# A change to a kernel

A Trainium2 kernel in Tile for eight cores. Each change is traced through the code before it is run; then its result is given, and at the end why.

## The inputs

From the reference program:

~~~python
D_MODEL = 1024
BATCH = 1
SEQ = 1024
DEPTH = 1
CHUNK = 64
D_MIX = D_MODEL
HEAD_DIM = 64
SGU_WIDTH = D_MIX // 4
SGU_HEADS = SGU_WIDTH // HEAD_DIM
SGU_BLOCK = 128
S5_WIDTH = D_MIX // 4
S5_GROUP = 16
S5_N_GROUPS = S5_WIDTH // S5_GROUP
S5_STATE = 64
S5_DT_MIN = 0.001
S5_DT_MAX = 0.1
ATTN_WIDTH = D_MIX // 2
ATTN_HEADS = ATTN_WIDTH // HEAD_DIM
BAND_CHUNKS = 9
BAND = BAND_CHUNKS * CHUNK
MAX_REL = 256
IN_COLS = 2 * SGU_WIDTH + S5_WIDTH + 3 * ATTN_WIDTH
OUT_NORM_GROUP = 64
N_EXPERT_GROUPS = 4
EXPERTS_PER_GROUP = 4
N_EXPERTS = N_EXPERT_GROUPS * EXPERTS_PER_GROUP
TOP_K = 2
D_EXPERT = D_MODEL // 4
EPS = 1e-6
NEG_INF = -1e30
kernel_name = "hybrid_chunk_causal_parallel_heads_hmoe"
~~~

The reference program's inputs, by name, type and shape, before any split over the cores:

~~~text
x: bfloat16 [1, 1024, 1024]
norm_mix: bfloat16 [1, 1024]
w_in: bfloat16 [1, 1024, 2304]
sgu_norm: bfloat16 [1, 256]
sgu_w: bfloat16 [1, 4, 128, 128]
sgu_b: bfloat16 [1, 4, 128]
s5_lambda_re: bfloat16 [1, 16, 64]
s5_lambda_im: bfloat16 [1, 16, 64]
s5_log_dt: bfloat16 [1, 16]
s5_b_re: bfloat16 [1, 16, 64, 16]
s5_b_im: bfloat16 [1, 16, 64, 16]
s5_c_re: bfloat16 [1, 16, 16, 64]
s5_c_im: bfloat16 [1, 16, 16, 64]
s5_d: bfloat16 [1, 256]
s5_glu_w: bfloat16 [1, 256, 256]
s5_glu_b: bfloat16 [1, 256]
q_norm: bfloat16 [1, 64]
k_norm: bfloat16 [1, 64]
rel_bias: bfloat16 [1, 8, 513]
out_norm: bfloat16 [1, 1024]
w_out: bfloat16 [1, 1024, 1024]
norm_ffn: bfloat16 [1, 1024]
router_group_w: bfloat16 [1, 1024, 4]
router_group_b: bfloat16 [1, 4]
router_expert_w: bfloat16 [1, 4, 1024, 4]
router_expert_b: bfloat16 [1, 4, 4]
w_gate: bfloat16 [1, 16, 1024, 256]
w_up: bfloat16 [1, 16, 1024, 256]
w_down: bfloat16 [1, 16, 256, 1024]
~~~

## The kernel

This version passes the check below. Parts that the changes do not touch are left out, as marked.

~~~python
import ml_dtypes
import numpy as np
import concourse.bass as bass
from concourse import mybir
from concourse.libnrt import CoreAddress, get_dma_mask_from_physical, logical_to_physical_core_id
DEBUG = False
G8 = [list(range(8))]
BF = mybir.dt.bfloat16
F16 = mybir.dt.float16
F32 = mybir.dt.float32
U32 = mybir.dt.uint32
A = mybir.AluOpType
ACT = mybir.ActivationFunctionType
X = mybir.AxisListType.X
EPS = 1e-6
def input_shard_spec():
    c8 = ("core_a", "core_b", "hbm")
    c4 = ("core_a", "core_b")
    s = {"rel_bias": (None, c8, None)}
    for k in ("s5_lambda_re", "s5_lambda_im"):
        s[k] = (None, c8, None)
    s["s5_log_dt"] = (None, c8)
# ... lines 23 to 28 left out
def _const_table():
    t = np.zeros((128, 1280), np.float32)
    i = np.arange(128)
    t[:, 0:128] = np.eye(128)
    t[:, 128:256] = np.eye(128)[::-1]
    t[:, 256:384] = (i[:, None] <= i[None, :])
    t[:, 384:640] = np.arange(256)[None, :]
    for e in range(4):
        t[e, 640 + 128 * e:640 + 128 * (e + 1)] = 1.0
    t[:, 1152:1156] = np.arange(4)[None, :] * 64.0 - 1.0
    t[:, 1156] = 1.0
    return t.astype(ml_dtypes.bfloat16)
def kernel(tc, ins, outs):
    nc = tc.nc
    out = outs[0]
    V, S, T, GP, SP = nc.vector, nc.scalar, nc.tensor, nc.gpsimd, nc.sync
    def dbg(name, ap, dtype=None):
        if DEBUG:
            d = nc.dram_tensor("dbg_" + name, list(ap.shape), dtype or ap.dtype)
            GP.dma_start(out=d[tuple(slice(None) for _ in ap.shape)], in_=ap)
    from contextlib import ExitStack
    with ExitStack() as es:
        E = mybir.EngineType
        es.enter_context(tc.manual_schedule(engines={E.SP, E.PE, E.DVE, E.Activation, E.Pool}))
        pool = es.enter_context(tc.tile_pool(name="sb", bufs=1))
        work = es.enter_context(tc.tile_pool(name="wk", bufs=2))
        psum = es.enter_context(tc.tile_pool(name="ps", bufs=1, space=bass.MemoryType.PSUM))
        def one(shape, dt, name="pone"):
            return psum.tile(shape, dt, name=name, tag="one", bufs=4)
        def big(shape, dt, name="pbig"):
            return psum.tile(shape, dt, name=name, tag="big", bufs=2)
        def sb(shape, dt, name, tag=None):
            return pool.tile(shape, dt, name=name, tag=tag or name)
        cst = sb([128, 1280], BF, "cst")
        ct = nc.inline_tensor(_const_table(), name="ctab")
        ident, J, UT, iota = cst[:, 0:128], cst[:, 128:256], cst[:, 256:384], cst[:, 384:640]
# ... lines 65 to 67 left out
        pid = SP.partition_id()
        xown = sb([128, 1024], BF, "xown")
        SP.dma_start(out=xown[:], in_=ins["x"][0, bass.ds(pid * 128, 128), :])
        S.dma_start(out=cst[:, 0:256], in_=ct[:, 0:256])
        S.dma_start(out=rows[0:8, :], in_=ins["norm_mix"][0].rearrange("(k p) -> k p", p=128))
        S.dma_start(out=rows[8:16, :], in_=ins["norm_ffn"][0].rearrange("(k p) -> k p", p=128))
        GP.dma_start(out=s5p[:, 0:1], in_=ins["s5_lambda_re"][0].rearrange("g p -> (g p)").unsqueeze(1))
        GP.dma_start(out=s5p[:, 1:2], in_=ins["s5_lambda_im"][0].rearrange("g p -> (g p)").unsqueeze(1))
        for g in range(2):
            GP.dma_start(out=s5p[64 * g:64 * g + 64, 2:3], in_=ins["s5_log_dt"][0, g:g + 1].partition_broadcast(64))
        erow = sb([1, 1024], BF, "erow", "uv")
        GP.dma_start(out=erow[:, 0:384], in_=ins["rel_bias"][0, 0:1, 129:513])
        w_in = ins["w_in"]
        wraw = sb([128, 8, 224], BF, "wraw")
# ... lines 82 to 84 left out
        def bcast_row(eng, name, ap, n):
            t = sb([128, n], BF, name)
            eng.dma_start(out=t[:], in_=ap.partition_broadcast(128))
            return t
# ... lines 89 to 96 left out
        def rsqrt_(ap):
            n = ap.free_size()
            GP.tensor_tensor(out=ap, in0=ap, in1=nhalf[:, 0:n].rearrange("p (a b) -> p a b", a=ap.shape[1])
                             if len(ap.shape) == 3 else nhalf[:, 0:n], op=A.pow)
# ... lines 101 to 105 left out
        xoT = xs[:, 0:1024].rearrange("p (k t) -> p k t", t=128)
# ... lines 107 to 110 left out
        S.activation(out=junk[:], in_=xown[:], func=ACT.Square, accum_out=xsf[:, 512:513])
        V.tensor_copy(out=xoT[:], in_=pt[:])
# ... lines 113 to 120 left out
        edram = nc.dram_tensor("edram", [1, 1024], BF)
        H = sb([128, 640], BF, "H")
        eap = edram[:, :]
        V.tensor_copy(out=erow[:, 384:1024], in_=erow[:, 383:384].broadcast_to([1, 640]))
        GP.dma_start(out=edram[:, :], in_=erow[:])
# ... lines 126 to 160 left out
        def ld(n):
            for _ in range(n):
                if loads:
                    dst, src = loads.pop(0)
                    SP.dma_start(out=dst, in_=src, allow_slow_non_contiguous=True)
        wout = sb([128, 8, 1024], BF, "wout")
# ... lines 167 to 179 left out
        for e in range(4):
            paced.append((wd[e][:], ins["w_down"][0, e].rearrange("(k p) f -> p k f", p=128)))
        def pace(eng, n=1):
            for _ in range(n):
                if paced:
                    dst, src = paced.pop(0)
                    eng.memset(dst[0:1, 0, 0:1], 0.0)
                    SP.dma_start(out=dst, in_=src)
# ... lines 188 to 190 left out
        V.tensor_copy(out=gT[:], in_=pg[:])
        xog = sb([128, 8, 128], F16, "xog", "late")
        PR = sb([128, 2, 9], F32, "PR")
        GP.memset(PR[:, 0, 0:1], 1.0)
        GP.memset(PR[:, 1, 0:1], 0.0)
        SE = sb([128, 2, 8, 2, 16], F32, "SE")
        OE = sb([128, 2, 9, 2, 16], F32, "OE")
        BE = sb([128, 2, 2, 16], F32, "BE")
        GP.memset(SE[:], 0.0)
        GP.memset(OE[:], 0.0)
        GP.memset(BE[:], 0.0)
        Z = [sb([128, 2, 192], F32, "Za"), sb([128, 2, 192], F32, "Zb")]
        GP.memset(Z[0][:, :, 0:64], 0.0)
        GP.memset(Z[1][:, :, 0:64], 0.0)
        TM = sb([128, 2, 4, 32], F32, "TM")
        GP.memset(TM[:], 0.0)
        Vt = sb([128, 8, 65], F16, "Vt")
        GP.memset(Vt[:, :, 64:65], 1.0)
        GP.tensor_tensor(out=xog[:], in0=xoT[:], in1=gT[:, 0:8].unsqueeze(2).broadcast_to([128, 8, 128]), op=A.mult)
        vown, rown = sb([128, 1], F32, "vown"), sb([128, 1], F32, "rown")
        GP.tensor_scalar(out=vown[:], in0=xsf[:, 512:513], scalar1=1.0 / 1024, scalar2=EPS, op0=A.mult, op1=A.add)
        GP.tensor_tensor(out=rown[:], in0=vown[:], in1=nhalf[:, 0:1], op=A.pow)
        vx = sb([128, 8], F32, "vx")
        rstd = sb([128, 8], F32, "rstd")
        GP.tensor_scalar(out=vx[:].unsqueeze(2), in0=xgf[:, :, 512:513], scalar1=1.0 / 1024, scalar2=EPS, op0=A.mult, op1=A.add)
        GP.tensor_tensor(out=rstd[:], in0=vx[:], in1=nhalf[:, 0:8], op=A.pow)
        pf = sb([128, 4], F32, "pf")
        V.tensor_copy(out=pf[:, 0:3], in_=s5p[:, 0:3])
        sc = sb([128, 24], F32, "sc")
        def c1(j):
            return sc[:, j:j + 1]
        RM = 12582912.0
        P1 = 6.28125
        P2 = float(2 * np.pi - 6.28125)
        LIM = 3.1415925
        S.activation(out=c1(0), in_=pf[:, 2:3], func=ACT.Exp)
        V.tensor_tensor(out=c1(1), in0=pf[:, 0:1], in1=c1(0), op=A.mult)
        whi = sb([128, 8, 224], F16, "whi")
        wlo = sb([128, 8, 128], BF, "wlo")
        for k in range(8):
            S.activation(out=whi[:, k, :], in_=wraw[:, k, :], func=ACT.Copy, scale=gT[:, k:k + 1])
        S.activation(out=c1(3), in_=c1(1), func=ACT.Exp)
        V.tensor_tensor(out=c1(4), in0=pf[:, 1:2], in1=c1(0), op=A.mult)
        V.tensor_scalar(out=c1(5), in0=c1(4), scalar1=float(np.pi / 2), scalar2=None, op0=A.add)
        V.tensor_scalar(out=sc[:, 13:15], in0=sc[:, 4:6], scalar1=float(1 / (2 * np.pi)), scalar2=RM, op0=A.mult, op1=A.add)
        V.tensor_scalar(out=sc[:, 13:15], in0=sc[:, 13:15], scalar1=-RM, scalar2=None, op0=A.add)
        V.scalar_tensor_tensor(out=sc[:, 4:6], in0=sc[:, 13:15], scalar=-P1, in1=sc[:, 4:6], op0=A.mult, op1=A.add)
        V.scalar_tensor_tensor(out=sc[:, 4:6], in0=sc[:, 13:15], scalar=-P2, in1=sc[:, 4:6], op0=A.mult, op1=A.add)
        V.tensor_scalar(out=sc[:, 4:6], in0=sc[:, 4:6], scalar1=-LIM, scalar2=LIM, op0=A.max, op1=A.min)
        S.activation(out=sc[:, 6:8], in_=sc[:, 4:6], func=ACT.Sin)
        for k in range(8):
            V.scalar_tensor_tensor(out=wlo[:, k, :], in0=wraw[:, k, 0:128], scalar=gT[:, k:k + 1],
                                   in1=whi[:, k, 0:128], op0=A.mult, op1=A.subtract)
        qkg = sb([128, 64], F32, "qkg")
        V.scalar_tensor_tensor(out=qkg[:], in0=qg[:], scalar=0.125, in1=kg[:], op0=A.mult, op1=A.mult)
        V.tensor_tensor(out=c1(9), in0=pf[:, 0:1], in1=pf[:, 0:1], op=A.mult)
        V.scalar_tensor_tensor(out=c1(9), in0=pf[:, 1:2], scalar=pf[:, 1:2], in1=c1(9), op0=A.mult, op1=A.add)
        V.reciprocal(out=c1(9), in_=c1(9))
        V.tensor_scalar(out=c1(10), in0=pf[:, 1:2], scalar1=-1.0, scalar2=None, op0=A.mult)
        id16 = sb([128, 128], F16, "id16")
        V.tensor_copy(out=id16[:], in_=ident)
        idf = sb([128, 128], F32, "idf")
        V.tensor_copy(out=idf[:], in_=ident)
        V.tensor_tensor(out=PR[:, 0, 1:2], in0=c1(7), in1=c1(3), op=A.mult)
        V.tensor_tensor(out=PR[:, 1, 1:2], in0=c1(6), in1=c1(3), op=A.mult)
        ctmp = sb([128, 2, 16], F32, "ctmp")
        def cmul(dre, dim, are, aim, bre, bim, n):
            t = ctmp[:, 0, 0:n]
            u = ctmp[:, 1, 0:n]
            V.tensor_scalar(out=t, in0=aim, scalar1=bim, scalar2=-1.0, op0=A.mult, op1=A.mult)
            V.tensor_scalar(out=u, in0=aim, scalar1=bre, scalar2=None, op0=A.mult)
            V.scalar_tensor_tensor(out=dre, in0=are, scalar=bre, in1=t, op0=A.mult, op1=A.add)
            V.scalar_tensor_tensor(out=dim, in0=are, scalar=bim, in1=u, op0=A.mult, op1=A.add)
        V.tensor_scalar(out=c1(8), in0=PR[:, 0, 1:2], scalar1=-1.0, scalar2=None, op0=A.add)
        cmul(c1(11), c1(12), c1(8), PR[:, 1, 1:2], pf[:, 0:1], c1(10), 1)
        V.tensor_scalar(out=sc[:, 11:13], in0=sc[:, 11:13], scalar1=c1(9), scalar2=None, op0=A.mult)
        Bb = sb([128, 2, 16], F32, "Bb")
# ... lines 268 to 272 left out
        t2 = sb([128, 9, 16], F32, "t2")
        def cexp(dst, pw, n, b, qs=(0, 1)):
            for q in qs:
                p0 = pw[:, q, :].unsqueeze(2).broadcast_to([128, n, 16])
                p1 = pw[:, 1 - q, :].unsqueeze(2).broadcast_to([128, n, 16])
                GP.tensor_tensor(out=t1[:, 0:n, :], in0=p0, in1=b[:, 0, :].unsqueeze(1).broadcast_to([128, n, 16]), op=A.mult)
                GP.tensor_tensor(out=t2[:, 0:n, :], in0=p1, in1=b[:, 1, :].unsqueeze(1).broadcast_to([128, n, 16]), op=A.mult)
                for g in range(2):
                    ps = slice(64 * g, 64 * g + 64)
                    GP.tensor_tensor(out=dst[ps, q, :, g, :], in0=t1[ps, 0:n, :], in1=t2[ps, 0:n, :],
                                     op=A.subtract if q == 0 else A.add)
        PRv = sb([128, 2, 8], F32, "PRv")
        for l in range(8):
            V.tensor_copy(out=PRv[:, :, 7 - l:8 - l], in_=PR[:, :, l:l + 1])
        def be():
            for g in range(2):
                ps = slice(64 * g, 64 * g + 64)
                GP.tensor_copy(out=BE[ps, 0, g, :], in_=Bb[ps, 0, :])
                GP.tensor_scalar(out=BE[ps, 1, g, :], in0=Bb[ps, 1, :], scalar1=-1.0, scalar2=None, op0=A.mult)
        qk = sb([128, 8, 384], F16, "qk")
        QKT = sb([128, 3, 1024], F16, "QKT")
        zs = sb([128, 8, 32], F32, "zs")
        Uc = sb([128, 8, 32], F32, "Uc")
        zq_, rq_ = {}, {}
        def proj(b):
            z = one([128, 2, 224], F32, "z")
            for u in range(2):
                i = 2 * b + u
                for k in range(8):
                    lhsT = xg[:, i, 128 * k:128 * (k + 1)]
                    T.matmul(z[:, u, :], lhsT=lhsT, rhs=whi[:, k, :], start=(k == 0), stop=False)
                    T.matmul(z[:, u, 0:128], lhsT=lhsT, rhs=wlo[:, k, :], start=False, stop=(k == 7))
            zq = work.tile([128, 2, 128], F32, name="zq")
            V.tensor_copy(out=zq[:], in_=z[:, :, 0:128])
            sq = work.tile([128, 4, 64], F32, name="sq")
            S.activation(out=sq[:].rearrange("p (u h) d -> p u (h d)", u=2), in_=z[:, :, 0:128], func=ACT.Square)
            ss = work.tile([128, 4], F32, name="ss")
            V.tensor_reduce(out=ss[:], in_=sq[:], axis=X, op=A.add)
            ev = work.tile([128, 2], F32, name="ev")
            V.tensor_scalar(out=ev[:], in0=vx[:, 2 * b:2 * b + 2], scalar1=EPS, scalar2=None, op0=A.mult)
            rq = work.tile([128, 2, 2], F32, name="rq")
            V.scalar_tensor_tensor(out=rq[:], in0=ss[:].rearrange("p (u h) -> p u h", h=2), scalar=1.0 / 64,
                                   in1=ev[:].unsqueeze(2).broadcast_to([128, 2, 2]), op0=A.mult, op1=A.add)
            rsqrt_(rq[:])
            for u in range(2):
                i = 2 * b + u
                S.activation(out=zs[:, i, :], in_=z[:, u, 192:224], func=ACT.Copy, scale=rstd[:, i:i + 1])
                SP.dma_start(out=Uc[16 * i:16 * (i + 1), :, :], in_=zs[:, i, :])
                S.activation(out=Vt[:, i, 0:64], in_=z[:, u, 128:192], func=ACT.Copy, scale=rstd[:, i:i + 1])
            zq_[b], rq_[b] = zq, rq
        def projB(b):
            zq, rq = zq_[b], rq_[b]
            qn = work.tile([128, 2, 2, 64], F32, name="qn")
            V.tensor_tensor(out=qn[:], in0=zq[:].rearrange("p u (h d) -> p u h d", d=64),
                            in1=rq[:].unsqueeze(3).broadcast_to([128, 2, 2, 64]), op=A.mult)
            V.tensor_tensor(out=qn[:, :, 0, :], in0=qn[:, :, 0, :], in1=qkg[:].unsqueeze(1).broadcast_to([128, 2, 64]), op=A.mult)
            dst = qk[:, 2 * b:2 * b + 2, :].rearrange("p u (a d) -> p u a d", d=64)
            V.tensor_copy(out=dst[:, :, 0, :], in_=qn[:, :, 0, :])
            V.tensor_copy(out=dst[:, :, 2:4, :], in_=qn[:, :, 1:2, :].broadcast_to([128, 2, 2, 64]))
            V.tensor_tensor(out=dst[:, :, 1, :], in0=qn[:, :, 0, :], in1=dst[:, :, 0, :], op=A.subtract)
            V.tensor_tensor(out=dst[:, :, 4:6, :], in0=qn[:, :, 1:2, :].broadcast_to([128, 2, 2, 64]),
                            in1=dst[:, :, 2:4, :], op=A.subtract)
        def projT(b):
            for u in range(2):
                i = 2 * b + u
                pq = one([128, 3, 128], F16, "pq")
                for a in range(3):
                    T.transpose(pq[:, a, :], qk[:, i, 128 * a:128 * (a + 1)], id16[:])
                S.copy(out=QKT[:, :, 128 * i:128 * (i + 1)], in_=pq[:])
        def oe():
            GP.tensor_scalar(out=OEn[:], in0=OE[:, 1, 1:9, :, :], scalar1=-1.0, scalar2=None, op0=A.mult)
        s5cf = sb([128, 2, 16], F32, "s5cf")
        OEn = sb([128, 8, 2, 16], F32, "OEn")
        AK = sb([128, 3, 7], F32, "AK")
        def ak(k):
            are, aim = AK[:, 0, k - 1:k], AK[:, 1, k - 1:k]
            V.tensor_scalar(out=ctmp[:, 0, 0:1], in0=aim, scalar1=aim, scalar2=-1.0, op0=A.mult, op1=A.mult)
            V.tensor_scalar(out=AK[:, 1, k:k + 1], in0=aim, scalar1=are, scalar2=2.0, op0=A.mult, op1=A.mult)
            V.scalar_tensor_tensor(out=AK[:, 0, k:k + 1], in0=are, scalar=are, in1=ctmp[:, 0, 0:1], op0=A.mult, op1=A.add)
        def aks():
            V.tensor_copy(out=AK[:, 0:2, 0:1], in_=PR[:, :, 8:9])
            for k in range(1, 7):
                ak(k)
            V.tensor_scalar(out=AK[:, 2, :], in0=AK[:, 1, :], scalar1=-1.0, scalar2=None, op0=A.mult)
        ST = sb([128, 2, 2, 128], F32, "ST")
        KT = sb([32, 8, 32], F32, "KT")
        s5df = sb([32, 1], F32, "s5df")
        U = sb([128, 2, 128], F32, "U")
        zt = sb([128, 2, 128], F32, "zt")
        done = []
        def gen_s5():
            for q in range(2):
                pst = one([128, 2, 128], F32, "pst")
                for hf in range(2):
                    T.transpose(pst[:, hf, :], SE[:, q, 4 * hf:4 * hf + 4, :, :].rearrange("p s g h -> p (s g h)"), idf[:])
                S.copy(out=ST[:, q, :, :], in_=pst[:])
            pu = one([128, 2, 128], F32, "pu")
# ... lines 370 to 373 left out
            yield
            px = one([128, 2, 128], F32, "px")
            for q in range(2):
                for hf in range(2):
                    T.matmul(px[:, q, :], lhsT=ST[:, q, hf, :], rhs=U[:, hf, :], start=(hf == 0), stop=(hf == 1))
            yield
            V.tensor_copy(out=Z[0][:, :, 64:192], in_=px[:])
            for k in range(7):
                a_, b_ = Z[k % 2], Z[(k + 1) % 2]
                d = 1 << k
                V.scalar_tensor_tensor(out=zt[:], in0=a_[:, :, 64 - d:192 - d], scalar=AK[:, 0, k:k + 1], in1=a_[:, :, 64:192],
                                       op0=A.mult, op1=A.add)
                V.scalar_tensor_tensor(out=b_[:, 0, 64:192], in0=a_[:, 1, 64 - d:192 - d], scalar=AK[:, 2, k:k + 1],
                                       in1=zt[:, 0, :], op0=A.mult, op1=A.add)
                V.scalar_tensor_tensor(out=b_[:, 1, 64:192], in0=a_[:, 0, 64 - d:192 - d], scalar=AK[:, 1, k:k + 1],
                                       in1=zt[:, 1, :], op0=A.mult, op1=A.add)
                if k % 2 == 0:
                    yield
            while not done:
                yield
            Hs = Z[1]
            py = one([128, 2, 128], F32, "py")
            for ht in range(2):
                T.matmul(py[:, ht, :], lhsT=TM[:, 0].rearrange("p t c -> p (t c)"), rhs=U[:, ht, :], start=True, stop=False)
                if ht == 1:
                    T.matmul(py[:, ht, :], lhsT=TM[:, 1].rearrange("p t c -> p (t c)"), rhs=U[:, 0, :], start=False, stop=False)
                T.matmul(py[:, ht, :], lhsT=OE[:, 0, 1 + 4 * ht:5 + 4 * ht].rearrange("p t g h -> p (t g h)"),
                         rhs=Hs[:, 0, 63:191], start=False, stop=False)
                T.matmul(py[:, ht, :], lhsT=OEn[:, 4 * ht:4 * ht + 4].rearrange("p t g h -> p (t g h)"),
                         rhs=Hs[:, 1, 63:191], start=False, stop=True)
            yield
            pyf = py[:].rearrange("p a b -> p (a b)")
            S.activation(out=y2[:], in_=pyf, func=ACT.Square)
            S.activation(out=yr[:], in_=pyf, func=ACT.Copy, scale=0.5)
            yield
            V.tensor_scalar(out=y2[:], in0=y2[:], scalar1=0.044715, scalar2=1.0, op0=A.mult, op1=A.add)
            V.tensor_tensor(out=y2[:], in0=y2[:], in1=yr[:], op=A.mult)
            yield
            S.activation(out=y2[:], in_=y2[:], func=ACT.Tanh, scale=2 * 0.7978845608028654)
            yield
            V.scalar_tensor_tensor(out=yg[:].rearrange("p a b -> p (a b)"), in0=y2[:], scalar=1.0, in1=yr[:], op0=A.add, op1=A.mult)
# ... lines 415 to 419 left out
            S.copy(out=ysend[:], in_=pyt[:].rearrange("p a (b c) -> p (a b) c", c=32))
            with tc.collective(replica_groups=G8, shared_outs=[yrecv[:]], sems=1) as cc:
                inc = cc.remote_dma_broadcast_einops(yrecv[:], ysend[:], remote_sem=cc.sems[0],
                                                     rearrange="R (S c) t f -> S (c t) R f", sizes={"t": 8})
                cc.wait_inc(cc.sems[0], inc, acquire=[yrecv[:]])
            dbg("yrecv", yrecv[:])
        def gen_s5w():
            yield from gen_oe()
            pk = one([32, 8, 32], F32, "pk")
            for q in range(2):
                T.matmul(pk[:].rearrange("p l c -> p (l c)"), lhsT=BE[:, q, :, :].rearrange("p g h -> p (g h)"),
                         rhs=OE[:, q, 0:8, :, :].rearrange("p l g h -> p (l g h)"), start=(q == 0), stop=(q == 1))
            yield
            S.copy(out=KT[:], in_=pk[:])
            yield
            V.scalar_tensor_tensor(out=KT[:, 0, :], in0=idf[0:32, 0:32], scalar=s5df[:], in1=KT[:, 0, :], op0=A.mult, op1=A.add)
            for s_ in range(4):
                ps = slice(32 * s_, 32 * s_ + 32)
                GP.tensor_copy(out=TM[ps, 0, s_:4, :], in_=KT[:, 0:4 - s_, :])
                GP.tensor_copy(out=TM[ps, 1, :, :], in_=KT[:, 4 - s_:8 - s_, :])
                if s_ % 2:
                    yield
            done.append(1)
        def gen_oe():
            GP.tensor_copy(out=s5cf[:], in_=s5c[:])
            GP.tensor_copy(out=s5df[:], in_=s5d[:])
            cexp(OE, PR, 9, s5cf, (0,))
            yield
            cexp(OE, PR, 9, s5cf, (1,))
            yield
            oe()
            yield
# ... lines 452 to 455 left out
        yrecv = sb([128, 8, 32], F32, "yrecv")
        oall = sb([128, 1024], F16, "oall")
        def gen_norm(src, dst, gain, scale, nm):
            sq_ = sb([128, 4, 64], F32, nm + "sq", "gnsq")
            S.activation(out=sq_[:].rearrange("p g d -> p (g d)"), in_=src, func=ACT.Square)
            yield
            r_ = sb([128, 4], F32, nm + "r")
            V.tensor_reduce(out=r_[:], in_=sq_[:], axis=X, op=A.add)
            V.tensor_scalar(out=r_[:], in0=r_[:], scalar1=scale * scale / 64, scalar2=EPS, op0=A.mult, op1=A.add)
            rsqrt_(r_[:])
            yield
            yield
            if scale != 1.0:
                V.tensor_scalar(out=r_[:], in0=r_[:], scalar1=scale, scalar2=None, op0=A.mult)
            for h in range(4):
                V.scalar_tensor_tensor(out=dst[:, 64 * h:64 * (h + 1)], in0=src[:, 64 * h:64 * (h + 1)], scalar=r_[:, h:h + 1],
                                       in1=gain[:, 64 * h:64 * (h + 1)], op0=A.mult, op1=A.mult)
# ... lines 473 to 477 left out
        oa = sb([128, 256], F32, "oa")
        def sgu_a():
            psg = one([128, 512], F32, "psg")
            for k in range(8):
                T.matmul(psg[:], lhsT=xog[:, k, :], rhs=wsgu[:, k, :], start=(k == 0), stop=(k == 7))
            S.activation(out=uv[:], in_=psg[:], func=ACT.Gelu_apprx_tanh, scale=rown[:])
            S.activation(out=junk[:, 0:256], in_=uv[:, 256:512], func=ACT.Square, accum_out=vst[:, 0:1])
        def gen_sgu():
            V.tensor_scalar(out=vst[:, 1:2], in0=vst[:, 0:1], scalar1=1.0 / 256, scalar2=EPS, op0=A.mult, op1=A.add)
            rsqrt_(vst[:, 1:2])
            pws = one([128, 4, 128], BF, "pws")
            for h in range(4):
                T.transpose(pws[:, h, :], sguw[:, h, :], ident)
            yield
            S.copy(out=wsT[:], in_=pws[:])
            GP.memset(wsT[64:128, :, 0:64], 0.0)
            pb = one([128, 4], BF, "pb")
            T.transpose(pb[:], sgub_r[:], ident[0:4, 0:4])
            yield
            V.tensor_copy(out=sgb[:], in_=pb[:])
            V.scalar_tensor_tensor(out=vn[:], in0=uv[:, 256:512], scalar=vst[:, 1:2], in1=sgun[:], op0=A.mult, op1=A.mult)
            yield
            pv = one([128, 256], F32, "pv")
            for h in range(4):
                T.matmul(pv[:, 64 * h:64 * (h + 1)], lhsT=wsT[:, h, :], rhs=vn[:, 64 * h:64 * (h + 1)], start=True, stop=True)
            yield
            for h in range(4):
                V.scalar_tensor_tensor(out=oa[:, 64 * h:64 * (h + 1)], in0=pv[:, 64 * h:64 * (h + 1)], scalar=sgb[:, h:h + 1],
                                       in1=uv[:, 64 * h:64 * (h + 1)], op0=A.add, op1=A.mult)
            yield from gen_norm(oa[:], oall[:, 0:256], onorm[:, 0:256], 1.0, "oa")
            yield
            yield from gen_ot(0)
        oT = sb([128, 8, 128], F16, "oT")
        def gen_ot(c):
            pot = one([128, 2, 128], F16, "pot")
            for k in range(2):
                T.transpose(pot[:, k, :], oall[:, 256 * c + 128 * k:256 * c + 128 * (k + 1)], id16[:])
            yield
            S.copy(out=oT[:, 2 * c:2 * c + 2, :], in_=pot[:])
        wrh = sb([128, 8, 20], BF, "wrh")
        wrl = sb([128, 8, 20], BF, "wrl")
        Ms = sb([128, 20], F32, "Ms")
        Mg = sb([128, 8, 20], F32, "Mg")
        Mh = sb([128, 8, 20], F16, "Mh")
        Ml = sb([128, 8, 20], BF, "Ml")
# ... lines 523 to 551 left out
        def att_s(i):
            j0 = max(0, i - 4)
            nb = i - j0 + 1
            nk = nb * 128
            ps = big([128, 1024], F32, "psS")
            for c0 in range(0, nk, 512):
                c1_ = min(nk, c0 + 512)
                ks = slice(j0 * 128 + c0, j0 * 128 + c1_)
                T.matmul(ps[:, c0:c1_], lhsT=QKT[:, 0, 128 * i:128 * (i + 1)], rhs=QKT[:, 1, ks], start=True, stop=False)
                T.matmul(ps[:, c0:c1_], lhsT=QKT[:, 0, 128 * i:128 * (i + 1)], rhs=QKT[:, 2, ks], start=False, stop=False)
                for c in range(c0, c1_, 128):
                    b = 4 - (nb - 1) + c // 128
                    T.matmul(ps[:, c:c + 128], lhsT=H[:, 512 - 128 * b:640 - 128 * b], rhs=J, start=False, stop=(c + 128 == c1_))
            nm = work.tile([128, 1], F32, name="nm")
            V.tensor_reduce(out=nm[:], in_=ps[:, 0:nk], axis=X, op=A.max, negate=True)
            pe = work.tile([128, 640], F16, name="pe")
            S.activation(out=pe[:, 0:nk], in_=ps[:, 0:nk], func=ACT.Exp, bias=nm[:])
            pe_[i] = pe
        def att_o(i):
            half, u = divmod(i, 4)
            j0 = max(0, i - 4)
            nb = i - j0 + 1
            ppt = one([128, 5, 128], F16, "ppt")
            for c in range(nb):
                T.transpose(ppt[:, c, :], pe_[i][:, 128 * c:128 * (c + 1)], id16[:])
            PT = work.tile([128, 5, 128], F16, name="PT")
            if i % 2:
                S.copy(out=PT[:, 0:nb, :], in_=ppt[:, 0:nb, :])
            else:
                V.tensor_copy(out=PT[:, 0:nb, :], in_=ppt[:, 0:nb, :])
            PT_[i] = PT
        def att_v(i):
            half, u = divmod(i, 4)
            j0 = max(0, i - 4)
            nb = i - j0 + 1
            PT = PT_[i]
            if u == 0:
                po_[half] = one([128, 4, 65], F32, "po")
            for c in range(nb):
                T.matmul(po_[half][:, u, :], lhsT=PT[:, c, :], rhs=Vt[:, j0 + c, :], start=(c == 0), stop=(c == nb - 1))
        def gen_attn(half):
            of = work.tile([128, 4, 65], F32, name="of")
            V.tensor_copy(out=of[:], in_=po_[half][:])
            osq = work.tile([128, 4, 65], F32, name="osq")
            S.activation(out=osq[:], in_=po_[half][:], func=ACT.Square)
            yield
            oss = work.tile([128, 4], F32, name="oss")
            V.tensor_reduce(out=oss[:], in_=osq[:, :, 0:64], axis=X, op=A.add)
            es2 = work.tile([128, 4], F32, name="es2")
# ... lines 601 to 608 left out
        yflat = yrecv[:].rearrange("p r c -> p (r c)")
        def gen_glu():
            pgt = one([128, 2, 128], F32, "pgt")
            for k in range(2):
                T.transpose(pgt[:, k, :], yflat[:, 128 * k:128 * (k + 1)], idf[:])
            yield
            yT = sb([128, 2, 128], F16, "yT")
            V.tensor_copy(out=yT[:], in_=pgt[:])
            yield
            pgl = one([128, 256], F32, "pgl")
            for k in range(2):
                T.matmul(pgl[:], lhsT=yT[:, k, :], rhs=gluw[:, k, :], start=(k == 0), stop=False)
            T.matmul(pgl[:], lhsT=UT[0:1, :], rhs=glub[:], start=False, stop=True)
            yield
            th = sb([128, 256], F32, "th")
            S.activation(out=th[:], in_=pgl[:], func=ACT.Tanh, scale=0.5)
            yield
            ob = sb([128, 256], F32, "ob")
            V.scalar_tensor_tensor(out=ob[:], in0=th[:], scalar=1.0, in1=yflat, op0=A.add, op1=A.mult)
            yield from gen_norm(ob[:], oall[:, 256:512], onorm[:, 256:512], 0.5, "ob")
            yield
            yield from gen_ot(1)
        def x2_start():
            for k in range(8):
                T.matmul(plg[:], lhsT=xoT[:, k, :], rhs=wrh[:, k, :], start=(k == 0), stop=False)
                T.matmul(plg[:], lhsT=xoT[:, k, :], rhs=wrl[:, k, :], start=False, stop=False)
            for n in range(2):
                cs = slice(512 * n, 512 * (n + 1))
                T.matmul(x2p[:, cs], lhsT=ident, rhs=xown[:, cs], start=True, stop=False)
        def x2_own(k0):
            for k in range(k0, k0 + 2):
                for n in range(2):
                    cs = slice(512 * n, 512 * (n + 1))
                    T.matmul(x2p[:, cs], lhsT=oT[:, k, :], rhs=wout[:, k, cs], start=False, stop=False)
        tasks = []
        def bg(n=1):
            for _ in range(n):
                for g_ in list(tasks):
                    try:
                        next(g_)
                    except StopIteration:
                        tasks.remove(g_)
        def drain():
            while tasks:
                bg()
        warm = big([128, 512], F32, "warm")
        for _ in range(16):
            T.matmul(warm[:], lhsT=ident, rhs=xown[:, 0:512], start=True, stop=True)
        proj(0)
        proj(1)
        cexp(SE, PRv, 8, Bb, (0,))
        projB(0)
        projT(0)
        ld(4)
        proj(2)
        sgu_a()
        projB(1)
        projT(1)
        cexp(SE, PRv, 8, Bb, (1,))
        GP.memset(H[0:64, 0:64], -1e30)
        GP.memset(H[64:128, 576:640], -1e30)
        ld(2)
        proj(3)
        ld(100)
        projB(2)
        att_s(0)
        projT(2)
        be()
        projB(3)
        aks()
        tasks += [gen_s5w()]
        att_s(1)
        projT(3)
        att_o(0)
        tasks += [gen_s5()]
        bg()
        for i in range(2, 8):
            att_s(i)
            bg()
            att_o(i - 1)
            bg()
            att_v(i - 2)
            bg()
            pace(GP, 2 if i < 4 else 1)
            if i == 3:
                tasks.append(gen_sgu())
            if i == 5:
                tasks.append(gen_attn(0))
            if i == 6:
                tasks.append(gen_fold())
        att_o(7)
        bg()
        att_v(6)
# ... lines 702 to 704 left out
        for _ in an:
            bg()
        drain()
        dbg("osend", osend[:])
        orecv = sb([128, 8, 64], F16, "orecv")
        with tc.collective(replica_groups=G8, shared_outs=[orecv[:]], sems=1) as cc:
            inc = cc.remote_dma_broadcast_einops(orecv[:], osend[:], remote_sem=cc.sems[0], rearrange="R p S f -> S p R f")
            cc.wait_inc(cc.sems[0], inc, acquire=[orecv[:]])
        x2p = big([128, 1024], F32, "x2p")
        plg = one([128, 20], F32, "plg")
        x2_start()
        x2_own(0)
        oflat = orecv[:].rearrange("p r c -> p (r c)")
        pot2 = one([128, 4, 128], F16, "pot2")
        for k in range(4):
            T.transpose(pot2[:, k, :], oflat[:, 128 * k:128 * (k + 1)], id16[:])
        V.tensor_copy(out=oT[:, 4:8, :], in_=pot2[:])
        x2_own(4)
        x2_own(6)
        for _ in gen_glu():
            pass
        dbg("oall", oall[:, 0:512])
        dbg("orecv", orecv[:])
        def lgk(k):
            T.matmul(plg[:], lhsT=oT[:, k, :], rhs=Mh[:, k, :], start=False, stop=False)
            T.matmul(plg[:], lhsT=oT[:, k, :], rhs=Ml[:, k, :], start=False, stop=(k == 3))
        for k in (0, 1, 4, 5, 6, 7, 2, 3):
            lgk(k)
        for n in range(2):
            cs = slice(512 * n, 512 * (n + 1))
            for k in range(2, 4):
                T.matmul(x2p[:, cs], lhsT=oT[:, k, :], rhs=wout[:, k, cs], start=False, stop=(k == 3))
        pace(GP, 20)
        late = sb([128, 8192], BF, "late")
        x2 = late[:, 0:2048].bitcast(F32)
        ss2 = sb([128, 4], F32, "ss2")
        for n in range(2):
            cs = slice(512 * n, 512 * (n + 1))
            S.activation(out=x2[:, cs], in_=x2p[:, cs], func=ACT.Square, accum_out=ss2[:, n:n + 1])
        V.tensor_tensor(out=ss2[:, 2:3], in0=ss2[:, 0:1], in1=ss2[:, 1:2], op=A.add)
        V.tensor_scalar(out=ss2[:, 3:4], in0=ss2[:, 2:3], scalar1=1.0 / 1024, scalar2=EPS, op0=A.mult, op1=A.add)
        rsqrt_(ss2[:, 3:4])
        r2 = ss2[:, 3:4]
        hb = sb([128, 1024], BF, "hb", "late2")
        for n in range(2):
            cs = slice(512 * n, 512 * (n + 1))
            S.activation(out=hb[:, cs], in_=x2p[:, cs], func=ACT.Copy, scale=r2)
        lg = sb([128, 20], F32, "lg")
        V.scalar_tensor_tensor(out=lg[:], in0=plg[:], scalar=r2, in1=rb[:], op0=A.mult, op1=A.add)
        dbg("lg", lg[:])
        g8 = sb([128, 2, 8], F32, "g8")
        GP.memset(g8[:], -3e38)
        V.tensor_copy(out=g8[:, 0, 0:4], in_=lg[:, 0:4])
# ... lines 758 to 760 left out
        V.max(out=mx[:, 0, :], in_=g8[:, 0, :])
        V.max_index(out=ix[:, 0, :], in_max=mx[:, 0, :], in_values=g8[:, 0, :])
        V.tensor_copy(out=ixf[:, 0, :], in_=ix[:, 0, :])
        oh = sb([128, 4], BF, "oh")
        V.tensor_scalar(out=oh[:], in0=iota[:, 0:4], scalar1=ixf[:, 0, 0:1], scalar2=None, op0=A.is_equal)
# ... lines 766 to 768 left out
        V.tensor_scalar(out=rt[:, 0:1], in0=mx[:, 0, 0:1], scalar1=-1.0, scalar2=None, op0=A.mult)
        S.activation(out=rt[:, 8:12], in_=lg[:, 0:4], func=ACT.Exp, bias=rt[:, 0:1], accum_out=rt[:, 1:2])
        et = sb([128, 4, 4], F32, "et")
        V.tensor_tensor(out=et[:], in0=lg[:, 4:20].rearrange("p (g e) -> p e g", e=4),
                        in1=oh[:].unsqueeze(1).broadcast_to([128, 4, 4]), op=A.mult)
        sl = sb([128, 4], F32, "sl")
        V.tensor_tensor(out=sl[:], in0=pc[:], in1=goff, op=A.add)
        V.tensor_reduce(out=g8[:, 1, 0:4], in_=et[:], axis=X, op=A.add)
        V.tensor_tensor(out=sl[:], in0=sl[:], in1=oh[:], op=A.mult)
        V.max(out=mx[:, 1, :], in_=g8[:, 1, :])
        slot = sb([128, 1], F32, "slot")
        V.tensor_reduce(out=slot[:], in_=sl[:], axis=X, op=A.add)
        V.max_index(out=ix[:, 1, :], in_max=mx[:, 1, :], in_values=g8[:, 1, :])
        Pm = sb([128, 256], BF, "Pm")
        V.tensor_scalar(out=Pm[:], in0=iota, scalar1=slot[:], scalar2=None, op0=A.is_equal)
        V.tensor_tensor(out=rt[:, 2:3], in0=mx[:, 1, 1:2], in1=mx[:, 1, 0:1], op=A.subtract)
        S.activation(out=rt[:, 3:4], in_=rt[:, 2:3], func=ACT.Exp)
        V.tensor_copy(out=ixf[:, 1, :], in_=ix[:, 1, :])
# ... lines 787 to 811 left out
        pgs = one([4, 8, 32], F32, "pgs")
        T.matmul(pgs[:].rearrange("p a b -> p (a b)"), lhsT=gates[:], rhs=Pm[:], start=True, stop=True)
        V.tensor_copy(out=hs[0:4, :, 8, :], in_=pgs[:])
        hr = late[:, 2048:4352].rearrange("p (a b c) -> p a b c", a=8, b=9)
        with tc.collective(replica_groups=G8, shared_outs=[hr[:]], sems=1) as cc:
            inc = cc.remote_dma_broadcast_einops(hr[:], hs[:], remote_sem=cc.sems[0], rearrange="R p S d c -> S p R d c")
            cc.wait_inc(cc.sems[0], inc, acquire=[hr[:]])
        dbg("hr", hr[:])
        V.tensor_copy(out=x2[:], in_=x2p[:])
        dbg("x2", x2[:])
        ppp = one([128, 2, 128], BF, "ppp")
        Pv = Pm[:].rearrange("p (s a c) -> p a s c", a=2, c=16)
        Pr = sb([128, 2, 8, 16], BF, "Pr")
        V.tensor_copy(out=Pr[:], in_=Pv)
        for a in range(2):
            T.transpose(ppp[:, a, :], Pr[:, a].rearrange("p s c -> p (s c)"), ident)
        PTm = sb([128, 2, 128], BF, "PTm")
        V.tensor_copy(out=PTm[:], in_=ppp[:])
        gbc = sb([128, 4, 256], BF, "gbc")
        HT = sb([128, 4, 2, 256], BF, "HT", "qk")
        for e in range(4):
# ... lines 833 to 846 left out
            sg = work.tile([128, 2, 256], BF, name="sg")
# ... lines 848 to 897 left out
~~~

## The check

Each version is built for the chip and then run in the instruction-level simulator with its race detector on. The run must end, and the outputs must be finite and agree with the reference within bounds. A version can fail by a data race, a semaphore race, a deadlock, NaN or inf, wrong values, a read of memory that it has not written, or a refusal by the build. The simulator fills memory that was never written with NaN and refuses most reads of bytes that still belong to an earlier tile. Tile gives a tile its slot at its first write; tiles of one tag take their slots in the order in which the code first writes them, while other ready work may be reordered; a deadlock over slots is found when the kernel is built.

## Change 1, to the kernel above

~~~diff
--- before.py
+++ after.py
@@ -75,6 +75,8 @@
         GP.dma_start(out=s5p[:, 1:2], in_=ins["s5_lambda_im"][0].rearrange("g p -> (g p)").unsqueeze(1))
         for g in range(2):
             GP.dma_start(out=s5p[64 * g:64 * g + 64, 2:3], in_=ins["s5_log_dt"][0, g:g + 1].partition_broadcast(64))
+        crow = sb([128, 128], BF, "crow", "Pm")
+        GP.dma_start(out=crow[:], in_=ct[:, 384:512])
         erow = sb([1, 1024], BF, "erow", "uv")
         GP.dma_start(out=erow[:, 0:384], in_=ins["rel_bias"][0, 0:1, 129:513])
         w_in = ins["w_in"]
@@ -199,9 +201,8 @@
         GP.memset(SE[:], 0.0)
         GP.memset(OE[:], 0.0)
         GP.memset(BE[:], 0.0)
-        Z = [sb([128, 2, 192], F32, "Za"), sb([128, 2, 192], F32, "Zb")]
-        GP.memset(Z[0][:, :, 0:64], 0.0)
-        GP.memset(Z[1][:, :, 0:64], 0.0)
+        Hs = sb([128, 2, 129], F32, "Hs")
+        GP.memset(Hs[:, :, 0:1], 0.0)
         TM = sb([128, 2, 4, 32], F32, "TM")
         GP.memset(TM[:], 0.0)
         Vt = sb([128, 8, 65], F16, "Vt")
@@ -230,7 +231,10 @@
         for k in range(8):
             S.activation(out=whi[:, k, :], in_=wraw[:, k, :], func=ACT.Copy, scale=gT[:, k:k + 1])
         S.activation(out=c1(3), in_=c1(1), func=ACT.Exp)
+        rdec = sb([128, 1], F32, "rdec")
+        S.activation(out=rdec[:], in_=c1(1), func=ACT.Exp, scale=8.0)
         V.tensor_tensor(out=c1(4), in0=pf[:, 1:2], in1=c1(0), op=A.mult)
+        V.tensor_copy(out=c1(16), in_=c1(4))
         V.tensor_scalar(out=c1(5), in0=c1(4), scalar1=float(np.pi / 2), scalar2=None, op0=A.add)
         V.tensor_scalar(out=sc[:, 13:15], in0=sc[:, 4:6], scalar1=float(1 / (2 * np.pi)), scalar2=RM, op0=A.mult, op1=A.add)
         V.tensor_scalar(out=sc[:, 13:15], in0=sc[:, 13:15], scalar1=-RM, scalar2=None, op0=A.add)
@@ -343,22 +347,27 @@
             GP.tensor_scalar(out=OEn[:], in0=OE[:, 1, 1:9, :, :], scalar1=-1.0, scalar2=None, op0=A.mult)
         s5cf = sb([128, 2, 16], F32, "s5cf")
         OEn = sb([128, 8, 2, 16], F32, "OEn")
-        AK = sb([128, 3, 7], F32, "AK")
-        def ak(k):
-            are, aim = AK[:, 0, k - 1:k], AK[:, 1, k - 1:k]
-            V.tensor_scalar(out=ctmp[:, 0, 0:1], in0=aim, scalar1=aim, scalar2=-1.0, op0=A.mult, op1=A.mult)
-            V.tensor_scalar(out=AK[:, 1, k:k + 1], in0=aim, scalar1=are, scalar2=2.0, op0=A.mult, op1=A.mult)
-            V.scalar_tensor_tensor(out=AK[:, 0, k:k + 1], in0=are, scalar=are, in1=ctmp[:, 0, 0:1], op0=A.mult, op1=A.add)
-        def aks():
-            V.tensor_copy(out=AK[:, 0:2, 0:1], in_=PR[:, :, 8:9])
-            for k in range(1, 7):
-                ak(k)
-            V.tensor_scalar(out=AK[:, 2, :], in0=AK[:, 1, :], scalar1=-1.0, scalar2=None, op0=A.mult)
+        CS = sb([128, 2, 128], F32, "CS")
+        SN = sb([128, 2, 128], F32, "SN")
+        def gen_phasors():
+            V.tensor_scalar(out=c1(17), in0=c1(16), scalar1=float(8 / (2 * np.pi)), scalar2=None, op0=A.mult)
+            V.tensor_scalar(out=c1(18), in0=c1(17), scalar1=RM, scalar2=None, op0=A.add)
+            V.tensor_scalar(out=c1(18), in0=c1(18), scalar1=-RM, scalar2=None, op0=A.add)
+            V.tensor_tensor(out=c1(17), in0=c1(17), in1=c1(18), op=A.subtract)
+            tu = sb([128, 2, 128], F32, "tu", "Zb")
+            tk = sb([128, 2, 128], F32, "tk", "zt")
+            V.tensor_scalar(out=tu[:, 0, :], in0=crow[:], scalar1=c1(17), scalar2=0.25, op0=A.mult, op1=A.add)
+            V.tensor_scalar(out=tu[:, 1, :], in0=crow[:], scalar1=c1(17), scalar2=None, op0=A.mult)
+            V.tensor_scalar(out=tk[:], in0=tu[:], scalar1=RM, scalar2=None, op0=A.add)
+            V.tensor_scalar(out=tk[:], in0=tk[:], scalar1=-RM, scalar2=None, op0=A.add)
+            V.tensor_tensor(out=tu[:], in0=tu[:], in1=tk[:], op=A.subtract)
+            S.activation(out=CS[:], in_=tu[:], func=ACT.Sin, scale=6.283185)
+            V.tensor_copy(out=SN[:, 0, :], in_=CS[:, 1, :])
+            V.tensor_scalar(out=SN[:, 1, :], in0=CS[:, 1, :], scalar1=-1.0, scalar2=None, op0=A.mult)
         ST = sb([128, 2, 2, 128], F32, "ST")
         KT = sb([32, 8, 32], F32, "KT")
         s5df = sb([32, 1], F32, "s5df")
         U = sb([128, 2, 128], F32, "U")
-        zt = sb([128, 2, 128], F32, "zt")
         done = []
         def gen_s5():
             for q in range(2):
@@ -377,30 +386,35 @@
                 for hf in range(2):
                     T.matmul(px[:, q, :], lhsT=ST[:, q, hf, :], rhs=U[:, hf, :], start=(hf == 0), stop=(hf == 1))
             yield
-            V.tensor_copy(out=Z[0][:, :, 64:192], in_=px[:])
-            for k in range(7):
-                a_, b_ = Z[k % 2], Z[(k + 1) % 2]
-                d = 1 << k
-                V.scalar_tensor_tensor(out=zt[:], in0=a_[:, :, 64 - d:192 - d], scalar=AK[:, 0, k:k + 1], in1=a_[:, :, 64:192],
-                                       op0=A.mult, op1=A.add)
-                V.scalar_tensor_tensor(out=b_[:, 0, 64:192], in0=a_[:, 1, 64 - d:192 - d], scalar=AK[:, 2, k:k + 1],
-                                       in1=zt[:, 0, :], op0=A.mult, op1=A.add)
-                V.scalar_tensor_tensor(out=b_[:, 1, 64:192], in0=a_[:, 0, 64 - d:192 - d], scalar=AK[:, 1, k:k + 1],
-                                       in1=zt[:, 1, :], op0=A.mult, op1=A.add)
-                if k % 2 == 0:
-                    yield
+            za = sb([128, 2, 128], F32, "za", "zt")
+            zb = sb([128, 2, 128], F32, "zb", "Zb")
+            cos2 = CS[:, 0:1, :].broadcast_to([128, 2, 128])
+            V.tensor_tensor(out=za[:], in0=px[:], in1=cos2, op=A.mult)
+            V.tensor_tensor(out=zb[:, 0, :], in0=px[:, 1, :], in1=SN[:, 0, :], op=A.mult)
+            V.tensor_tensor(out=zb[:, 1, :], in0=px[:, 0, :], in1=SN[:, 1, :], op=A.mult)
+            V.tensor_tensor(out=za[:], in0=za[:], in1=zb[:], op=A.add)
+            yield
+            rb_ = rdec[:].broadcast_to([128, 128])
+            for q in range(2):
+                V.tensor_tensor_scan(out=zb[:, q, :], data0=rb_, data1=za[:, q, :], initial=0.0, op0=A.mult, op1=A.add)
+            yield
+            V.tensor_tensor(out=za[:], in0=zb[:], in1=cos2, op=A.mult)
+            zc = sb([128, 2, 128], F32, "zc", "ob")
+            V.tensor_tensor(out=zc[:, 0, :], in0=zb[:, 1, :], in1=SN[:, 1, :], op=A.mult)
+            V.tensor_tensor(out=zc[:, 1, :], in0=zb[:, 0, :], in1=SN[:, 0, :], op=A.mult)
+            V.tensor_tensor(out=Hs[:, :, 1:129], in0=za[:], in1=zc[:], op=A.add)
+            yield
             while not done:
                 yield
-            Hs = Z[1]
             py = one([128, 2, 128], F32, "py")
             for ht in range(2):
                 T.matmul(py[:, ht, :], lhsT=TM[:, 0].rearrange("p t c -> p (t c)"), rhs=U[:, ht, :], start=True, stop=False)
                 if ht == 1:
                     T.matmul(py[:, ht, :], lhsT=TM[:, 1].rearrange("p t c -> p (t c)"), rhs=U[:, 0, :], start=False, stop=False)
                 T.matmul(py[:, ht, :], lhsT=OE[:, 0, 1 + 4 * ht:5 + 4 * ht].rearrange("p t g h -> p (t g h)"),
-                         rhs=Hs[:, 0, 63:191], start=False, stop=False)
+                         rhs=Hs[:, 0, 0:128], start=False, stop=False)
                 T.matmul(py[:, ht, :], lhsT=OEn[:, 4 * ht:4 * ht + 4].rearrange("p t g h -> p (t g h)"),
-                         rhs=Hs[:, 1, 63:191], start=False, stop=True)
+                         rhs=Hs[:, 1, 0:128], start=False, stop=True)
             yield
             pyf = py[:].rearrange("p a b -> p (a b)")
             S.activation(out=y2[:], in_=pyf, func=ACT.Square)
@@ -422,7 +436,9 @@
                 inc = cc.remote_dma_broadcast_einops(yrecv[:], ysend[:], remote_sem=cc.sems[0],
                                                      rearrange="R (S c) t f -> S (c t) R f", sizes={"t": 8})
                 cc.wait_inc(cc.sems[0], inc, acquire=[yrecv[:]])
-            dbg("yrecv", yrecv[:])
+            for _ in range(6):
+                yield
+            yield from gen_glu()
         def gen_s5w():
             yield from gen_oe()
             pk = one([32, 8, 32], F32, "pk")
@@ -628,18 +644,6 @@
             yield from gen_norm(ob[:], oall[:, 256:512], onorm[:, 256:512], 0.5, "ob")
             yield
             yield from gen_ot(1)
-        def x2_start():
-            for k in range(8):
-                T.matmul(plg[:], lhsT=xoT[:, k, :], rhs=wrh[:, k, :], start=(k == 0), stop=False)
-                T.matmul(plg[:], lhsT=xoT[:, k, :], rhs=wrl[:, k, :], start=False, stop=False)
-            for n in range(2):
-                cs = slice(512 * n, 512 * (n + 1))
-                T.matmul(x2p[:, cs], lhsT=ident, rhs=xown[:, cs], start=True, stop=False)
-        def x2_own(k0):
-            for k in range(k0, k0 + 2):
-                for n in range(2):
-                    cs = slice(512 * n, 512 * (n + 1))
-                    T.matmul(x2p[:, cs], lhsT=oT[:, k, :], rhs=wout[:, k, cs], start=False, stop=False)
         tasks = []
         def bg(n=1):
             for _ in range(n):
@@ -656,31 +660,30 @@
             T.matmul(warm[:], lhsT=ident, rhs=xown[:, 0:512], start=True, stop=True)
         proj(0)
         proj(1)
-        cexp(SE, PRv, 8, Bb, (0,))
+        gen_phasors()
+        sgu_a()
+        proj(2)
         projB(0)
         projT(0)
         ld(4)
-        proj(2)
-        sgu_a()
+        cexp(SE, PRv, 8, Bb, (0,))
+        proj(3)
         projB(1)
         projT(1)
-        cexp(SE, PRv, 8, Bb, (1,))
         GP.memset(H[0:64, 0:64], -1e30)
         GP.memset(H[64:128, 576:640], -1e30)
+        att_s(0)
         ld(2)
-        proj(3)
+        projB(2)
+        cexp(SE, PRv, 8, Bb, (1,))
+        projT(2)
         ld(100)
-        projB(2)
-        att_s(0)
-        projT(2)
+        att_s(1)
+        projB(3)
+        att_o(0)
+        projT(3)
         be()
-        projB(3)
-        aks()
-        tasks += [gen_s5w()]
-        att_s(1)
-        projT(3)
-        att_o(0)
-        tasks += [gen_s5()]
+        tasks += [gen_s5w(), gen_s5()]
         bg()
         for i in range(2, 8):
             att_s(i)
@@ -689,7 +692,7 @@
             bg()
             att_v(i - 2)
             bg()
-            pace(GP, 2 if i < 4 else 1)
+            pace(GP, 2)
             if i == 3:
                 tasks.append(gen_sgu())
             if i == 5:
@@ -710,37 +713,35 @@
         with tc.collective(replica_groups=G8, shared_outs=[orecv[:]], sems=1) as cc:
             inc = cc.remote_dma_broadcast_einops(orecv[:], osend[:], remote_sem=cc.sems[0], rearrange="R p S f -> S p R f")
             cc.wait_inc(cc.sems[0], inc, acquire=[orecv[:]])
-        x2p = big([128, 1024], F32, "x2p")
+        x2p = [big([128, 512], F32, "x2p0"), big([128, 512], F32, "x2p1")]
         plg = one([128, 20], F32, "plg")
-        x2_start()
-        x2_own(0)
+        for k in range(8):
+            T.matmul(plg[:], lhsT=xoT[:, k, :], rhs=wrh[:, k, :], start=(k == 0), stop=False)
+            T.matmul(plg[:], lhsT=xoT[:, k, :], rhs=wrl[:, k, :], start=False, stop=False)
+        for n in range(2):
+            cs = slice(512 * n, 512 * (n + 1))
+            T.matmul(x2p[n][:], lhsT=ident, rhs=xown[:, cs], start=True, stop=False)
+            for k in range(4):
+                T.matmul(x2p[n][:], lhsT=oT[:, k, :], rhs=wout[:, k, cs], start=False, stop=False)
         oflat = orecv[:].rearrange("p r c -> p (r c)")
         pot2 = one([128, 4, 128], F16, "pot2")
         for k in range(4):
             T.transpose(pot2[:, k, :], oflat[:, 128 * k:128 * (k + 1)], id16[:])
         V.tensor_copy(out=oT[:, 4:8, :], in_=pot2[:])
-        x2_own(4)
-        x2_own(6)
-        for _ in gen_glu():
-            pass
-        dbg("oall", oall[:, 0:512])
-        dbg("orecv", orecv[:])
-        def lgk(k):
-            T.matmul(plg[:], lhsT=oT[:, k, :], rhs=Mh[:, k, :], start=False, stop=False)
-            T.matmul(plg[:], lhsT=oT[:, k, :], rhs=Ml[:, k, :], start=False, stop=(k == 3))
-        for k in (0, 1, 4, 5, 6, 7, 2, 3):
-            lgk(k)
         for n in range(2):
             cs = slice(512 * n, 512 * (n + 1))
-            for k in range(2, 4):
-                T.matmul(x2p[:, cs], lhsT=oT[:, k, :], rhs=wout[:, k, cs], start=False, stop=(k == 3))
+            for k in range(4, 8):
+                T.matmul(x2p[n][:], lhsT=oT[:, k, :], rhs=wout[:, k, cs], start=False, stop=(k == 7))
+        for k in range(8):
+            T.matmul(plg[:], lhsT=oT[:, k, :], rhs=Mh[:, k, :], start=False, stop=False)
+            T.matmul(plg[:], lhsT=oT[:, k, :], rhs=Ml[:, k, :], start=False, stop=(k == 7))
         pace(GP, 20)
         late = sb([128, 8192], BF, "late")
         x2 = late[:, 0:2048].bitcast(F32)
         ss2 = sb([128, 4], F32, "ss2")
         for n in range(2):
             cs = slice(512 * n, 512 * (n + 1))
-            S.activation(out=x2[:, cs], in_=x2p[:, cs], func=ACT.Square, accum_out=ss2[:, n:n + 1])
+            S.activation(out=x2[:, cs], in_=x2p[n][:], func=ACT.Square, accum_out=ss2[:, n:n + 1])
         V.tensor_tensor(out=ss2[:, 2:3], in0=ss2[:, 0:1], in1=ss2[:, 1:2], op=A.add)
         V.tensor_scalar(out=ss2[:, 3:4], in0=ss2[:, 2:3], scalar1=1.0 / 1024, scalar2=EPS, op0=A.mult, op1=A.add)
         rsqrt_(ss2[:, 3:4])
@@ -748,7 +749,7 @@
         hb = sb([128, 1024], BF, "hb", "late2")
         for n in range(2):
             cs = slice(512 * n, 512 * (n + 1))
-            S.activation(out=hb[:, cs], in_=x2p[:, cs], func=ACT.Copy, scale=r2)
+            S.activation(out=hb[:, cs], in_=x2p[n][:], func=ACT.Copy, scale=r2)
         lg = sb([128, 20], F32, "lg")
         V.scalar_tensor_tensor(out=lg[:], in0=plg[:], scalar=r2, in1=rb[:], op0=A.mult, op1=A.add)
         dbg("lg", lg[:])
@@ -817,7 +818,8 @@
             inc = cc.remote_dma_broadcast_einops(hr[:], hs[:], remote_sem=cc.sems[0], rearrange="R p S d c -> S p R d c")
             cc.wait_inc(cc.sems[0], inc, acquire=[hr[:]])
         dbg("hr", hr[:])
-        V.tensor_copy(out=x2[:], in_=x2p[:])
+        for n in range(2):
+            V.tensor_copy(out=x2[:, 512 * n:512 * (n + 1)], in_=x2p[n][:])
         dbg("x2", x2[:])
         ppp = one([128, 2, 128], BF, "ppp")
         Pv = Pm[:].rearrange("p (s a c) -> p a s c", a=2, c=16)
~~~

### Trace

1. The hunks, in order.
 - `crow`, [128,128] BF, tag "Pm", loaded from `ct[:, 384:512]` on the Pool queue.
 - `Z` goes; `Hs` [128,2,129] F32 arrives with column 0 zeroed.
 - `rdec` and `c1(16)` are new, written by ScalarE and VectorE.
 - `AK`/`aks` and the `zt` allocation go; `CS`, `SN`, `gen_phasors` come, with `tu` on tag "Zb" and `tk` on tag "zt".
 - `gen_s5`: seven doubling steps become rotate, scan, rotate back; `za` on "zt", `zb` on "Zb", `zc` on "ob".
 - `gen_glu` is called from `gen_s5` after the collective and six yields.
 - `x2_start`/`x2_own` go.
 - The opening calls are reordered: `sgu_a`, `proj(2)`, `proj(3)`, `att_s(0)`, `att_s(1)` move up.
 - `pace(GP, 2)` on every trip.
 - `x2p` becomes two [128,512] tiles of tag "big"; the logits and output matmuls are re-sequenced.
 - The readers of `x2p` follow the list form.

2. `crow`. Columns 384:512 of the table are `np.arange(256)` entries 0..127, exact in bf16. `Pm` on the same tag is first written near the end, after `gen_phasors` has read `crow`. The Pool queue writes it before any V read. Closed.

3. Phase. Is `c1(16)` taken before `sc[:, 4:6]` is reduced in place? Yes: the copy follows the `c1(4)` product directly, ahead of the two `scalar_tensor_tensor` reductions. `c1(17)` becomes 8·angle/2π minus its rounding, so it lies within ±0.5. `tu` at index 127 is at most 63.75 in size; after the RM rounding it is within ±0.5, and scale 6.283185 keeps the Sin argument within about 3.1415925, the value of `LIM`. `sc` has 24 columns, so 16..18 exist; lines 268 to 272 are not shown.

4. Scan algebra. `za` = (re·cos + im·sin, im·cos − re·sin), since `SN[:, 0]` is sin and `SN[:, 1]` is −sin. The scan multiplies by `rdec` = exp(8·c1(1)), the modulus of the eighth power, which matches the old `AK` seed `PR[:, :, 8:9]`. Rotating back gives re·cos − im·sin and im·cos + re·sin. The result lands in `Hs[:, :, 1:129]`, and the matmuls read 0:128, which is the old 63:191 with the zero before chunk 0. Each VectorE instruction here has at most one PSUM input (`px`), which the Trainium skill's PSUM page allows. Values agree.

5. Tags "Zb", "zt", "ob". Order of first writes: `tu` then `zb`; `tk` then `za`; `zc` then `ob`. Each is 128·2·4 = 1024 bytes per partition. Every earlier tile's last read precedes the later tile's first write in code: `tu` ends at the Sin, `zc` at the `Hs` add, and `ob` is written inside `gen_glu`, later in the same generator. No cycle here.

6. Opening order, pool `work`, `bufs=2`. The lines are `zq = work.tile([128, 2, 128], F32, name="zq")`, then `V.tensor_copy(out=zq[:], in_=z[:, :, 0:128])` in `proj`; the last reader is in `projB`: `V.tensor_tensor(out=qn[:], in0=zq[:]...)`. No `bufs` override is given, so "zq" has two slots, and so has "rq".
 Old order: `proj(0)` (slot 0), `proj(1)` (slot 1), `projB(0)` frees slot 0, `proj(2)` takes it, `projB(1)` frees slot 1, `proj(3)` takes it. At most two are live.
 New order: `proj(0)`, `proj(1)`, `gen_phasors()`, `sgu_a()`, `proj(2)`, then `projB(0)`. At `proj(2)` both slots are held by `zq_[0]` and `zq_[1]`, and neither has been through its `projB`.

7. Does anything release a slot before `proj(2)` writes? Between `proj(1)` and `proj(2)` stand `gen_phasors`, which touches `sc`, `crow`, `tu`, `tk`, `CS`, `SN`, and `sgu_a`, which touches `xog`, `wsgu`, `uv`, `junk`, `vst`. Neither reads `zq`. Inside `proj` itself `zq` is only written. So the third `zq` needs the slot that `projB(0)`'s product frees.

8. Could `projB(0)` run first? Its reader is on VectorE, as is the blocked write. The kernel opens `tc.manual_schedule(engines={E.SP, E.PE, E.DVE, E.Activation, E.Pool})`, which names DVE and all the others, so the written order appears to hold on that queue; the skill calls the VectorE queue strict FIFO. The third `zq` copy stands ahead of the `qn` product and waits for its completion: VectorE waits on itself. Only a builder that pulls `projB(0)` forward despite the manual schedule would escape. The `rq` write repeats the pattern: `rq_[0]` is also read only by `projB(0)`.

9. The same count later: after `projB(0)` comes `proj(3)` before `projB(1)`, with `zq` 1, 2 and 3 live. This is a second instance of three tiles in two slots. By contrast `pe` is safe: `att_s(0)`, `att_s(1)`, `att_o(0)`, then `att_s(2)` keeps two live.

10. `sgu_a` now precedes `ld(4)`. Is `wsgu` among `loads`? Lines 126 to 160 are left out, so this cannot be settled; if it were, the read would be of unwritten bytes.

11. Early scores. `att_s(0)` reads `QKT` columns 0..127 and `att_s(1)` reads up to 255, all written by `projT(0)`. Both `H` memsets precede `att_s(0)`. Closed by those lines.

12. PSUM "one", four slots. At the eighth `bg`, `py`, `pws` and `po_[0]` are live, and `ppt` makes four. For `gen_glu`, `pgt` comes around the nineteenth `bg`, beside `po_[1]` and `ppt`; `gen_fold` is hidden. No excess in the printed lines.

13. PSUM "big". `x2p0` and `x2p1` hold both slots until the copies into `x2` after the `hr` collective. A "big" tile in lines 787 to 811 would find no slot; those lines are left out. Each accumulation group has its own bank, begins with `start=True` on the identity product and stops at k == 7; `plg` likewise. `oT[:, 2:4]` is complete because `drain()` exhausts `gen_s5`, including `gen_ot(1)`.

14. Weighing. The arithmetic of the new scan holds. The reordered prologue writes a third `zq` while two unread ones fill the two slots, and the freeing reader sits behind that write on the same manually ordered engine. It is independent of timing and is met early, at build time. The unseen `loads` list and the "big" slots are lesser, unproven risks. The forecast is a deadlock over the `zq` slots.

Verdict before the run: it deadlocks (chance of passing: 11 in 100).

### Result

The version deadlocked.

~~~text
concourse.bass_interp.DeadlockException: Deadlock detected!
Tile zq_509 (needed by I-510, InstTensorCopy from kernel.py::310) is waiting for a slot of tag 'zq' (without tag= or offset=, a tile's tag is its name) of pool 'wk' (bufs=2); all of that tag's slots are held by zq_384, zq_434.
If the tiles on a line above must be live at the same time, raise bufs= for their tag or give some of them another tag.
Core 0, ins I-512, InstActivation from kernel.py::312 deadlocked waiting for instruction I-510, InstTensorCopy from kernel.py::310 to complete in instruction I-512
Core 0, ins I-514, InstTensorReduce from kernel.py::314 deadlocked waiting for instruction I-512, InstActivation from kernel.py::312 to complete in instruction I-514
Core 0, ins I-514, InstTensorReduce from kernel.py::314 deadlocked waiting for instruction I-510, InstTensorCopy from kernel.py::310 to start in instruction I-514
Core 0, ins I-516, InstTensorScalarPtr from kernel.py::316 deadlocked waiting for instruction I-514, InstTensorReduce from kernel.py::314 to start in instruction I-516
Core 0, ins I-518, InstTensorScalarPtr from kernel.py::318 deadlocked waiting for instruction I-514, InstTensorReduce from kernel.py::314 to complete in instruction I-518
Core 0, ins I-518, InstTensorScalarPtr from kernel.py::318 deadlocked waiting for instruction I-516, InstTensorScalarPtr from kernel.py::316 to complete in instruction I-518
Core 0, ins I-519, InstTensorTensor from kernel.py::101 deadlocked waiting for instruction I-518, InstTensorScalarPtr from kernel.py::318 to complete in instruction I-519
Core 0, ins I-520, InstActivation from kernel.py::323 deadlocked waiting for instruction I-512, InstActivation from kernel.py::312 to start in instruction I-520
Core 0, ins I-521, InstDMACopy from kernel.py::324 deadlocked waiting for instruction I-520, InstActivation from kernel.py::323 to complete in instruction I-521
Core 0, ins I-522, InstActivation from kernel.py::3
~~~

## Why change 1 failed

Another version passed the same check. Against the failing version:

~~~diff
--- before.py
+++ after.py
@@ -297,7 +297,7 @@
         QKT = sb([128, 3, 1024], F16, "QKT")
         zs = sb([128, 8, 32], F32, "zs")
         Uc = sb([128, 8, 32], F32, "Uc")
-        zq_, rq_ = {}, {}
+        z_, zq_, rq_ = {}, {}, {}
         def proj(b):
             z = one([128, 2, 224], F32, "z")
             for u in range(2):
@@ -306,6 +306,9 @@
                     lhsT = xg[:, i, 128 * k:128 * (k + 1)]
                     T.matmul(z[:, u, :], lhsT=lhsT, rhs=whi[:, k, :], start=(k == 0), stop=False)
                     T.matmul(z[:, u, 0:128], lhsT=lhsT, rhs=wlo[:, k, :], start=False, stop=(k == 7))
+            z_[b] = z
+        def projA(b):
+            z = z_[b]
             zq = work.tile([128, 2, 128], F32, name="zq")
             V.tensor_copy(out=zq[:], in_=z[:, :, 0:128])
             sq = work.tile([128, 4, 64], F32, name="sq")
@@ -660,20 +663,24 @@
             T.matmul(warm[:], lhsT=ident, rhs=xown[:, 0:512], start=True, stop=True)
         proj(0)
         proj(1)
+        projA(0)
         gen_phasors()
+        proj(2)
+        projA(1)
         sgu_a()
-        proj(2)
         projB(0)
         projT(0)
         ld(4)
         cexp(SE, PRv, 8, Bb, (0,))
         proj(3)
+        projA(2)
         projB(1)
         projT(1)
         GP.memset(H[0:64, 0:64], -1e30)
         GP.memset(H[64:128, 576:640], -1e30)
         att_s(0)
         ld(2)
+        projA(3)
         projB(2)
         cexp(SE, PRv, 8, Bb, (1,))
         projT(2)
~~~

In `proj`, `zq = work.tile([128, 2, 128], F32, name="zq")` takes a slot at `V.tensor_copy(out=zq[:], in_=z[:, :, 0:128])`. The pool `wk` is opened with `bufs=2`, and a slot comes back only after the product in `projB` has read the tile. The old order `proj(0)`, `proj(1)`, `projB(0)`, `proj(2)` kept at most two alive. The change runs `proj(0)`, `proj(1)`, `gen_phasors()`, `sgu_a()`, `proj(2)`, and only then `projB(0)`.

The third tile, `zq_509`, needed by I-510, therefore finds `zq_384` and `zq_434` holding both slots. The reads that would free them, in `projB(0)` and `projB(1)`, both stand behind I-510 in the written order of VectorE, under `tc.manual_schedule` naming `E.DVE`. I-512, I-514 and the rest wait in turn. The message names the slot and its holders; that the first blocked reader is `projB(0)`'s product is read from the code, where the `qn` product is the only printed read of `zq`, since the printed part of the message stops before naming it. The deciding rule comes from the message and code: two slots per tag, freed by the last reader, written order kept.

The repair moves the `zq` write into `projA` and stores `z` in `z_`. The order `projA(0)`, `projA(1)`, `projB(0)`, `projA(2)`, `projB(1)`, `projA(3)`, `projB(2)` keeps at most two `zq` alive, so it cures the cycle. The matmuls of `proj(2)` can still run ahead, because they write only `z`.

On a chip. The build stops while the instructions are being ordered, so no program exists and nothing reaches a chip.

The trace in hindsight. The forecast was right, by the right cause. Steps 6 to 8 decided it: three `zq` tiles for two slots, with the freeing reader behind the blocked write.

Step 8 is false in "`rq_[0]` is also read only by `projB(0)`": `rsqrt_(rq[:])` in `proj` reads it too, on Pool; `projB(0)` is only the last reader.

Step 9's second instance, `proj(3)` before `projB(1)`, is real in the failing order; the passing version has `projA(3)` after `projB(1)`, so it is gone there.

Step 10's doubt about `wsgu` is settled for the simulator: the passing version also has `sgu_a()` before `ld(4)`. Step 13 is inexact in "`plg` likewise": the `plg` group begins on the product of `xoT` and `wrh`, not on the identity product, though it too stops at k == 7. Steps 10, 12 and 13 leaned on left-out lines; in step 12 "around the nineteenth `bg`" depends on yields in the omitted lines of `gen_s5`.

To carry over. When calls that fill a rotating tag are moved ahead of the calls that read it last, under a schedule that keeps the written order, count the live tiles at each new allocation against `bufs`, tag by tag.
